# A change to a kernel

A Trainium2 kernel in raw Bass. Each change is traced through the code before it is run; then its result is given, and at the end why.

## The inputs

From the reference program:

~~~python
D_MODEL = 1024
BATCH = 1
SEQ = 256
DEPTH = 2
N_META = 16
HEAD_DIM = 64
A_Q_HEADS = D_MODEL // HEAD_DIM
A_KV_HEADS = A_Q_HEADS // 4
IDX_HEADS = 8
IDX_DIM = 64
B_HEADS = D_MODEL // HEAD_DIM
D_FF = 4 * D_MODEL
BLOCK = 128
TOPK_MAX = 256
ROPE_THETA = 10000.0
EPS = 1e-6
N_A = DEPTH // 2
N_B = DEPTH - N_A
A_Q_W = A_Q_HEADS * HEAD_DIM
A_KV_W = A_KV_HEADS * HEAD_DIM
IDX_Q_W = IDX_HEADS * IDX_DIM
A_SPLITS = (A_Q_W, A_Q_W + A_KV_W, A_Q_W + 2 * A_KV_W,
            A_Q_W + 2 * A_KV_W + IDX_Q_W, A_Q_W + 2 * A_KV_W + IDX_Q_W + IDX_DIM)
A_IN_W = A_SPLITS[-1] + IDX_HEADS
B_W = B_HEADS * HEAD_DIM
KV_IN_W = 2 * B_W + B_HEADS
N_MIXERS = 2
N_CONV_LAYERS = (DEPTH + N_MIXERS - 1) // N_MIXERS
N_ATTN_LAYERS = DEPTH // N_MIXERS
CONV_WIDTH = 3
ATT_HEADS = 8
ATT_HEAD_DIM = D_MODEL // (2 * ATT_HEADS)
Q_BLOCK = 128
PEER_HEADS = 8
PEER_KEYS = 128
PEER_N_EXPERTS = PEER_KEYS * PEER_KEYS
PEER_TOPK = 16
PEER_QK_DIM = 256
PEER_HALF = PEER_QK_DIM // 2
def setup_inputs(seed=0):
    out = dict(first_inputs(seed))
    for name, value in second_inputs(seed + 1).items():
        if name != "x":
            out[name + "_2"] = value
    return out
def setup_inputs(seed=0):
    import zlib
    import numpy as np
    out = dict(_drawn_inputs(seed))
    spreads = {}
    factors = {'a_q_gain': 8.0,
     'a_k_gain': 8.0,
     'kv_norm': 6.09,
     'kv_k_gain': 8.0,
     'b_q_gain': 8.0,
     'attn_subln_g_2': 23.29}
    for name, (base, spread) in spreads.items():
        noise = np.random.default_rng([zlib.crc32(name.encode()), seed]).standard_normal(out[name].shape)
        drawn = base * np.exp(spread * noise) if base else spread * noise
        out[name] = __import__('jax').numpy.asarray(drawn.astype(out[name].dtype))
    for name, factor in factors.items():
        out[name] = (out[name] * factor).astype(out[name].dtype)
    return out
~~~

## The kernel

This version passes the check below. Parts that the changes do not touch are left out, as marked.

~~~python
import math
from contextlib import ExitStack
import numpy as np
import concourse.bass as bass
from concourse import mybir
F32 = mybir.dt.float32
F32R = mybir.dt.float32r
U32 = mybir.dt.uint32
ALU = mybir.AluOpType
ACT = mybir.ActivationFunctionType
AX = mybir.AxisListType
P = 128
D = 1024
KC = D // P
SEQ = 256
N_META = 16
T = SEQ + N_META
FF = 4 * D
HD = 64
HEADS = 16
TILE_N = 512
# ... lines 22 to 25 left out
GONE = -3.0e38
TOPK = 64
# ... lines 28 to 35 left out
SLOTS = PEER_HEADS * PK
RING = 8
# ... lines 38 to 40 left out
ROWS = [(0, N_META), (N_META, P), (N_META + P, P)]
# ... lines 42 to 45 left out
G_F, G_BK, G_BV, G_BQ, G_BOUT = 23, 24, 26, 28, 30
# ... lines 47 to 50 left out
VEC = {}
def _vec_layout():
    at = 0
# ... lines 54 to 62 left out
    at = 0
# ... lines 64 to 69 left out
def build(nc, xT_in, w_stream, ada_w, tab_in, vec_in, alibi_in, subkeys, experts, lam_in, subln_in, out):
    ctx = ExitStack()
    with ctx:
        def sb(name, shape, dt=F32):
            return ctx.enter_context(nc.sbuf_tensor(name, shape, dt))
        def sem(name):
            return ctx.enter_context(nc.semaphore(name))
        def twin(name, shape, at):
            return nc.alloc_sbuf_tensor_at(name, shape, F32R, offset=at)
        at = -(-nc.sbuf_base // 32) * 32
# ... lines 80 to 83 left out
        at = -(-nc.sbuf_base // 32) * 32
        hT = sb("hT", [P, KC, T])
        hTl = twin("hTl", [P, KC, T], at)
        hTh = sb("hTh", [P, KC, T], F32R)
# ... lines 88 to 93 left out
        ident_r = sb("ident_r", [P, P], F32R)
        negsel_r = sb("negsel_r", [P, 16], F32R)
# ... lines 96 to 100 left out
        banks = [ctx.enter_context(nc.psum_tensor(f"bank{i}", [P, TILE_N], F32)) for i in range(8)]
        def carve(start):
            at = [start]
            def take(*shape, dt=F32):
                n = int(np.prod(shape))
                ap = arena[:, at[0]:at[0] + n]
                at[0] += n
                assert at[0] <= ARENA, at[0]
                if dt is U32:
                    ap = ap.bitcast(dt)
                if len(shape) == 1:
                    return ap
                names = "abcd"[:len(shape)]
                return ap.rearrange(f"p ({' '.join(names)}) -> p {' '.join(names)}",
                                    **{k: s for k, s in zip(names, shape)})
            take.at = at
            return take
# ... lines 118 to 125 left out
        ATT = first.at[0]
# ... lines 127 to 132 left out
        m = carve(ATT)
        qA = m(8, T)
        kA = m(2, T)
        vA = m(3, 256)
        wiA = m(16)
# ... lines 138 to 155 stand in the diff
        cth = arena_twin("cth", [P, T], m.at[0])
        m(T)
# ... lines 158 to 174 stand in the diff
        RINGN = RING * 2 * D
        g_ring = arena[:, 0:RINGN].rearrange("p (r n) -> p r n", r=RING)
        peer = carve(RINGN)
        pqT = peer(2, 2, SEQ)
        hrow = peer(2, D)
# ... lines 180 to 247 left out
        def vcol(name, i=0, n=1):
            at, _ = VEC[name]
            return vec[:, at + i:at + i + n]
        ident, ones = table("ident"), table("ones")
        causal = table("causal")
# ... lines 253 to 258 left out
        hn_hi, hn_split, kv_hi, kv_split = sem("hn_hi"), sem("hn_split"), sem("kv_hi"), sem("kv_split")
        ot_split, h1_hi, h1_split = sem("ot_split"), sem("h1_hi"), sem("h1_split")
        mod_hi, mod_split, zc_hi, zc_split = sem("mod_hi"), sem("mod_split"), sem("zc_hi"), sem("zc_split")
        lin_done = sem("lin_done")
        sq_ready, ss_ready, rt_ready, hn_ready = sem("sq_ready"), sem("ss_ready"), sem("rt_ready"), sem("hn_ready")
        res_done = sem("res_done")
        dve_seq, act_seq, pool_seq = sem("dve_seq"), sem("act_seq"), sem("pool_seq")
        ki_roped, wi_ready, qi_roped, v_ready = sem("ki_roped"), sem("wi_ready"), sem("qi_roped"), sem("v_ready")
        pair_sq, pair_ss, pair_rt, pair_done = sem("pair_sq"), sem("pair_ss"), sem("pair_rt"), sem("pair_done")
# ... lines 268 to 275 stand in the diff
        silu_done, ada_summed, ada_red, ada_ready = sem("silu_done"), sem("ada_summed"), sem("ada_red"), sem("ada_ready")
        mod_ready, xa_ready = sem("mod_ready"), sem("xa_ready")
        conv_copied, conv_z, conv_ready = sem("conv_copied"), sem("conv_z"), sem("conv_ready")
        xn_ready, mean_done, xc_done, sq2_done, var_done, rt2_done, ln_done = (
            sem("xn_ready"), sem("mean_done"), sem("xc_done"), sem("sq2_done"), sem("var_done"), sem("rt2_done"),
            sem("ln_done"))
        hrow_done, hrow_copied, pq_copied, sk_done, sc_copied = (
            sem("hrow_done"), sem("hrow_copied"), sem("pq_copied"), sem("sk_done"), sem("sc_copied"))
        ts_shift, ts_exp, idx_ready, gate_ready = sem("ts_shift"), sem("ts_exp"), sem("idx_ready"), sem("gate_ready")
        g_landed = [sem(f"g_landed{r}") for r in range(RING)]
        slot_used = [sem(f"slot_used{r}") for r in range(RING)]
        dot_done, diag_ready, f_copied, ft_done = (
            sem("dot_done"), sem("diag_ready"), sem("f_copied"), sem("ft_done"))
        d_qk, d_v, d_s, d_smd, d_nm, d_exp, d_ad, d_ptd, d_ptc, d_pvd, d_oc, d_sqd, d_ssd, d_rtd, d_on = (
            sem("d_qk"), sem("d_v"), sem("d_s"), sem("d_smd"), sem("d_nm"), sem("d_exp"), sem("d_ad"), sem("d_ptd"),
# ... lines 291 to 302 stand in the diff
        def _(sp):
            sp.dma_start(xT[:, :, :], xT_in).then_inc(x_landed, 16)
# ... lines 305 to 316 left out
        def _(pool):
# ... lines 318 to 377 left out
        def _(pe):
# ... lines 379 to 387 left out
            def chunk(g, c, dst, rhs, ready=None):
                pe.wait_ge(lo_done, CPT * g + c + 1)
                for kc in range(KC):
                    if ready:
                        ready(kc)
                    last = mm3(dst, wparts(g, kc, c * P, (c + 1) * P), rhs(kc), kc == 0, kc == KC - 1)
                last.then_inc(lin_done, 1)
            def rows(g, c0, n, dst, lhs, inc):
                pe.wait_ge(lo_done, CPT * g + -(-(c0 + n) // P))
                for kc in range(KC):
                    last = mm3(dst, lhs(kc), wparts(g, kc, c0, c0 + n), kc == 0, kc == KC - 1)
                if inc:
                    last.then_inc(lin_done, inc)
            def after(sem_, n):
                return lambda kc: pe.wait_ge(sem_, n + kc + 1)
            def norm_sums(i, n0):
                if i:
                    pe.wait_ge(ada_ready, i)
                for kc in range(KC):
                    pe.wait_ge(sq_ready, 8 * i + kc + 1)
# ... lines 408 to 477 stand in the diff
                        if g > g0:
                            pe.wait_ge(res_done, done0 + c + 1)
                        chunk(g, c, banks[c][:, 0:n], rhs)
            def mlp(layer, n0):
                n = T - n0
                g0 = G_W1[layer]
                rhs = parts(hTh, hTl, n0, T)
                def up(p, s, wait):
                    for c in range(CPT):
# ... lines 487 to 489 left out
                        for kc in range(KC):
                            if not wait and c == 0:
                                pe.wait_ge(hn_split, 8 * (1, 3)[layer] + kc + 1)
                            last = mm3(banks[c][:, 0:n], wparts(g0 + s, kc, c * P, (c + 1) * P), rhs(kc), kc == 0,
# ... lines 494 to 551 left out
            for n in range(2 * IDX_HEADS):
                r, h = 1 + n // IDX_HEADS, n % IDX_HEADS
                q0, nq = ROWS[r]
# ... lines 555 to 558 left out
                bank = banks[4 + n % 4][:, 0:w]
# ... lines 560 to 562 left out
            for n in range(4):
# ... lines 564 to 566 left out
                elif n == 1:
                    pe.wait_ge(v_ready, 3)
                elif n == 3:
# ... lines 570 to 572 left out
                    pair_sums(n)
                chunk(g, c + 1, banks[b + 1][:, 0:T], h_all)
            pair_sums(4)
            pe.wait_ge(pair_done, 5)
            attention(0)
            pe.wait_ge(ot_split, 6)
            out_proj(G_AOUT, T, h_all, 0)
            ada_reduce(0)
            norm_sums(1, 0)
            mlp(0, 0)
            ada_reduce(1)
# ... lines 584 to 586 left out
            for kc in range(KC):
                pe.wait_ge(kv_split, kc + 1)
                last = mm3(banks[0][0:16, 0:T], wparts(G_F, kc, 0, 16), kv_all(kc), kc == 0, kc == KC - 1)
            last.then_inc(lin_done, CPT)
# ... lines 591 to 609 left out
            for x in range(2):
                g = G_BV + x
                for half in range(2):
                    c0 = half * TILE_N // 2
                    for r, (q0, nq) in enumerate(ROWS):
                        if x and half == 0:
                            pe.wait_ge(v_ready, 3 + r + 1)
                        rows(g, c0, TILE_N // 2, banks[r][0:nq, c0:c0 + TILE_N // 2], parts(kvh, kvl, q0, q0 + nq),
                             ((0, 0, 2), (1, 0, 1))[half][r])
            pe.wait_ge(v_ready, 9)
            pe.wait_ge(hn_split, 24)
            normed_chunks(G_BQ, 8, SEQ, parts(hTh, hTl, N_META, T))
            pe.wait_ge(pair_done, 5 + 16)
# ... lines 623 to 629 stand in the diff
            mlp(1, N_META)
            ada_reduce(3)
            def layer_norm(i):
                if i == 0:
                    pe.wait_ge(ada_ready, 4)
                for kc in range(KC):
                    pe.wait_ge(xn_ready, (0, 16, 24, 40)[i] + kc + 1)
                    last = mm(banks[4][:, 0:SEQ], table("ones_mean"), xnT[:, kc], start=kc == 0, stop=kc == KC - 1)
                last.then_inc(mean_done, 1)
                for kc in range(KC):
                    pe.wait_ge(sq2_done, 8 * i + kc + 1)
                    last = mm(banks[5][:, 0:SEQ], table("ones_mean"), sq2T[:, kc], start=kc == 0, stop=kc == KC - 1)
                last.then_inc(var_done, 1)
            def peer_layer(layer):
                def slot(s):
                    t, r = s // SLOTS, s % RING
                    pe.wait_ge(diag_ready, 2 * SLOTS * layer + s + 1)
                    for b in range(2):
                        last = mm(banks[2 * t + b][:, :], diag[:, r], g_ring[:, r, D + b * TILE_N:D + (b + 1) * TILE_N],
# ... lines 649 to 743 left out
            def d_turn(n):
# ... lines 745 to 748 left out
                for kt in range(r + 1):
                    last = nc.tensor.transpose(banks[6 + n % 2][:, kt * P:(kt + 1) * P], d_a[:, n % 2, kt * P:(kt + 1) * P],
                                               ident)
                last.then_inc(d_ptd, 1)
            def d_values(n):
# ... lines 754 to 757 left out
                for kt in range(r + 1):
                    last = mm(banks[h // 4][:, (h % 4) * P:(h % 4 + 1) * P], d_at[:, n % 2, kt * P:(kt + 1) * P],
                              dv[:, kt, h * P:(h + 1) * P], start=kt == 0, stop=kt == r)
                last.then_inc(d_pvd, 1)
            N = len(items_d)
            for n in range(N + 3):
                if n < N:
                    d_scores(n)
                if 2 <= n < N + 2:
                    d_turn(n - 2)
                if n >= 3:
                    d_values(n - 3)
# ... lines 770 to 782 stand in the diff
                        pe.wait_ge(xn_ready, 24 + c + 1)
                    chunk(G_WO + x, c, banks[c][:, 0:SEQ], h2)
# ... lines 785 to 788 left out
        def _(act):
            af = nc.scalar.activation
            seq = [0]
            def link(ins):
                seq[0] += 1
                ins.then_inc(act_seq, 1)
                act.wait_ge(act_seq, seq[0])
# ... lines 796 to 808 left out
            def norm_squares(i, n0, chunks):
                for kc in chunks:
                    if i:
                        act.wait_ge(res_done, 8 * (i - 1) + kc + 1)
                    af(sqT[:, kc, n0:T], xT[:, kc, n0:T], ACT.Square).then_inc(sq_ready, 1)
# ... lines 814 to 818 left out
            def norm_root(i, n0):
                af(warm[:, :], vcol("eps", 0), ACT.Sqrt)
# ... lines 821 to 848 stand in the diff
                    act.wait_ge(h1_done, p * (2 * CPT) + (32 * layer + m + 1))
                    at = bass.ds(p * (2 * CPT) + m, 1)
                    nc.scalar.copy(h1h[:, at, 0:n], h1T[:, at, 0:n]).then_inc(h1_hi, 1)
# ... lines 852 to 891 left out
            def pair_root(n, w, scale, eps):
# ... lines 893 to 895 left out
                af(rt[:, n % 2, 0:w], banks[4 + (n % 2 if n < 5 else (n - 5) % 2)][:, 0:w], ACT.Sqrt, scale=scale,
                   bias=vcol("eps", eps)).then_inc(pair_rt, 1)
# ... lines 898 to 900 left out
            for r, (q0, nq) in enumerate(ROWS):
                act.wait_ge(lin_done, CPT * G_KV + (3, 4, 4)[r])
                src = banks[2][0:nq, 0:256] if r == 0 else banks[3][:, 256 * (r - 1):256 * r]
# ... lines 904 to 907 left out
            for n in range(2 * IDX_HEADS):
# ... lines 909 to 912 left out
                af(reluA[:, n % 2, 0:w], banks[4 + n % 4][:, 0:w], ACT.Relu).then_inc(logit_relu, 1)
            for n in range(1, 5):
                g, c = G_Q + (n - 1) // 2, 2 * ((n - 1) % 2)
                if n >= 2:
                    pair_root(n - 1, T, 1.0 / HD, 0)
                pair_squares(n, g, c, Q_BANK[n - 1])
                split_hi(g + 1, c)
# ... lines 920 to 926 stand in the diff
            hi_parts(hTh, hT, 0, T, hn_ready, hn_hi, 8)
# ... lines 928 to 931 left out
            hi_parts(hTh, hT, 0, T, hn_ready, hn_hi, 24)
# ... lines 933 to 951 left out
            for x in range(2):
                split_hi(G_BV + x + 1, 0, 2)
                split_hi(G_BV + x + 1, 1, 2)
                for r, (q0, nq) in enumerate(ROWS):
# ... lines 956 to 958 left out
                        split_hi(G_BV + x + 1, 3, CPT)
# ... lines 960 to 966 stand in the diff
            hi_parts(hTh, hT, N_META, T, hn_ready, hn_hi, 32)
# ... lines 968 to 970 left out
            def layer_norm(i):
                for kc in range(KC):
                    act.wait_ge(xc_done, 8 * i + kc + 1)
                    af(sq2T[:, kc], xnT[:, kc], ACT.Square).then_inc(sq2_done, 1)
# ... lines 975 to 1071 left out
            for n in range(N + 2):
                if n < N:
                    r, h = items_d[n]
                    w = (r + 1) * P
                    for p in range(2):
# ... lines 1077 to 1080 left out
                        af(d_p[:, k % 4, 0:w], d_sm[:, k % 4, 0:w], ACT.Exp, bias=d_nmx[:, k:k + 1],
                           accum_out=d_sum[:, k:k + 1]).then_inc(d_exp, 1)
                if n >= 2:
# ... lines 1084 to 1090 left out
                    if h == A_HEADS - 1:
                        act.wait_ge(d_pvd, x + 1)
                        for b in range(2):
                            nc.scalar.copy(d_o[:, r, b * TILE_N:(b + 1) * TILE_N], banks[b][:, :]).then_inc(d_oc, 1)
            for r in range(2):
                act.wait_ge(d_oc, 2 * r + 2)
                af(d_o2[:, r], d_o[:, r], ACT.Square).then_inc(d_sqd, 1)
            for r in range(2):
                act.wait_ge(d_ssd, r + 1)
# ... lines 1100 to 1106 stand in the diff
            split_his(G_WO + 2)
            layer_norm(2)
# ... lines 1109 to 1112 left out
        def _(dve):
            v = nc.vector
            seq = [0]
            def link(ins):
                seq[0] += 1
                ins.then_inc(dve_seq, 1)
                dve.wait_ge(dve_seq, seq[0])
            def mark(ins):
                seq[0] += 1
                ins.then_inc(dve_seq, 1)
            def settle():
                dve.wait_ge(dve_seq, seq[0])
            def split_lo(g, c, p=0):
                dve.wait_ge(hi_done, p * (2 * CPT) + (CPT * g + c + 1))
                cols = slice(c * P, (c + 1) * P)
# ... lines 1128 to 1132 left out
            def lo_part(dst, src, hi, hi_sem, n, done):
                dve.wait_ge(hi_sem, n)
                v.tensor_tensor(dst, src, hi.bitcast(F32), ALU.subtract).then_inc(done, 1)
# ... lines 1136 to 1146 left out
            def turned_lo(n, q0, nq, b):
                src = banks[6 + b][:, :].rearrange("p (c q) -> p c q", c=4)[:, :, 0:nq]
                piece = slice(4 * b, 4 * b + 4)
                lo_part(hTl[:, piece, q0:q0 + nq], src, hTh[:, piece, q0:q0 + nq], ot_copied, n + 1, ot_split)
            def rope(a, b, out_a, out_b, done):
# ... lines 1152 to 1158 left out
                v.tensor_tensor(out_b, rope_t[:, 2], rope_t[:, 3], ALU.add).then_inc(done, 1)
            def residual(g0, n0, last_of_tile):
                for x in range(2):
                    for g in range(g0 + x * last_of_tile, g0 + (x + 1) * last_of_tile - 1):
                        split_los(g + 1)
                    for c in range(CPT):
                        g = g0 + x * last_of_tile + last_of_tile - 1
                        dve.wait_ge(lin_done, CPT * g + c + 1)
# ... lines 1167 to 1232 stand in the diff
                    return h1T[:, bass.ds(p * (2 * CPT) + m, 1), 0:n].rearrange("p a n -> p (a n)")
                def hidden_lo(p, m):
                    at = bass.ds(p * (2 * CPT) + m, 1)
                    flat = lambda a: a[:, at, 0:n].rearrange("p a n -> p (a n)")
                    lo_part(flat(h1l), hidden(p, m), flat(h1h), h1_hi, p * (2 * CPT) + (32 * layer + m + 1), h1_split)
                def two(p, s, before):
# ... lines 1239 to 1283 left out
            for n in range(2 * IDX_HEADS):
# ... lines 1285 to 1289 left out
                before = scoreA[:, r - 1, 0:w] if h else causal[:, T - w:T]
                v.scalar_tensor_tensor(scoreA[:, r - 1, 0:w], reluA[:, n % 2, 0:w], wiA[:, 8 * (r - 1) + h:8 * (r - 1) + h + 1],
                                       before, ALU.mult, ALU.add).then_inc(logit_used, 1)
            dve.wait_ge(logit_used, 2 * IDX_HEADS)
            for n in range(1, 5):
                if n < 3:
                    split_lo(4, 2 * n - 2)
# ... lines 1297 to 1307 stand in the diff
            squares(0, T)
            residual(G_W2[0], 0, 4)
            ada_add(1)
            norm_scale(2, 0, [(kvT, kvh, kvl, "kv_norm", 0, kv_hi, kv_split, 0), (hT, hTh, hTl, "attn_norm", 8, hn_hi, hn_split, 16)])
            split_los(G_BK)
            dve.wait_ge(fz_done, 1)
            link(v.tensor_scalar(fz[0:16, 3], fz[0:16, 0], 0.0, None, ALU.min))
# ... lines 1315 to 1319 left out
            def chunk_norms(g0, n0, w, gain, dst):
                for x in range(8):
# ... lines 1322 to 1325 left out
                    link(v.reciprocal(rinv[:, 1, 0:w], rt[:, n % 2, 0:w]))
                    v.scalar_tensor_tensor(dst[:, x], banks[x % CPT][:, 0:w], vcol(gain), rinv[:, 1, 0:w], ALU.mult,
                                           ALU.mult).then_inc(pair_done, 1)
            chunk_norms(G_BK, 0, T, "gain_bk", kB)
            split_los(G_BV + 1)
# ... lines 1331 to 1338 stand in the diff
            squares(1, SEQ)
            residual(G_W2[1], N_META, 4)
            dve.wait_ge(ada_ready, 3)
            def modulate_chunk(i, dst, c):
                v.tensor_scalar(dst[:, c, 0:SEQ], x2[:, c], adaM[:, i, 8 + c:9 + c], adaM[:, i, c:c + 1], ALU.mult,
                                ALU.add).then_inc(mod_ready, 1)
            def modulate_lo(i, dst, c):
                lo_part(hTl[:, c, 0:SEQ], dst[:, c, 0:SEQ], hTh[:, c, 0:SEQ], mod_hi, 8 * i + c + 1, mod_split)
            def layer_norm(i, dst=None):
# ... lines 1348 to 1354 left out
                scaled = []
# ... lines 1356 to 1558 left out
            for r in range(2):
                dve.wait_ge(d_sqd, r + 1)
                v.tensor_reduce(d_ss[:, r], heads(d_o2[:, r]), AX.X, ALU.add).then_inc(d_ssd, 1)
            for r in range(2):
                dve.wait_ge(d_rtd, r + 1)
                link(v.reciprocal(d_ri[:, r], d_rt[:, r]))
                link(v.tensor_tensor(heads(d_o[:, r]), heads(d_o[:, r]),
                                     d_ri[:, r].unsqueeze(2).to_broadcast([P, A_HEADS, P]), ALU.mult))
# ... lines 1567 to 1573 stand in the diff
            layer_norm(3)
def _chunked(a):
    a = np.asarray(a).reshape(-1, KC, P)
    return a.transpose(2, 0, 1).reshape(P, -1)
def _tiles(w):
    k, n = w.shape
    w = w.reshape(k // D, KC, P, n // TILE_N, TILE_N)
    return w.transpose(3, 0, 2, 1, 4).reshape(-1, P, KC, TILE_N)
def _constants():
    tab = np.zeros((P, N_TAB), np.float32)
    def put(name, a):
        at, n = TAB[name]
        tab[:a.shape[0], at:at + n] = a
    part = np.arange(P)
# ... lines 1588 to 1592 left out
    inv = np.float32(1.0) / (np.float32(10000.0) ** (np.arange(0, HD, 2, dtype=np.float32) / np.float32(HD)))
# ... lines 1594 to 1634 left out
        at, n = VEC[name]
# ... lines 1636 to 1641 left out
    for name, src in (("gain_q", "a_q_gain"), ("gain_k", "a_k_gain")):
# ... lines 1643 to 1672 left out
~~~

## The check

Each version is built for the chip and then run in the instruction-level simulator with its race detector on. The run must end, and the outputs must be finite and agree with the reference within bounds. A version can fail by a data race, a semaphore race, a deadlock, NaN or inf, wrong values, a read of memory that it has not written, or a refusal by the build. The simulator fills memory that was never written with NaN and refuses most reads of bytes that still belong to an earlier tile.

## Change 1, to the kernel above

~~~diff
--- before.py
+++ after.py
@@ -138,18 +138,22 @@
         maskA = m(2, T)
         top8 = m(8)
         scoreA = m(2, T)
-        att_oA = carve(m.at[0])(3, D)
+        after_mask = m.at[0]
         qiA = m(4, T)
         kiA = m(2, T)
         reluA = m(2, T)
         rope_t = m(4, T)
         pairn = m(2, T)
         sq_pair = m(2, 2, T)
+        m = carve(after_mask)
+        ptA = [m(1, HEADS, N_META), m(2, HEADS, P), m(3, HEADS, P)]
+        smA, pA = m(2, 4, T), m(2, 4, T)
+        after_a = m.at[0]
         m = carve(ATT)
-        att_oB = carve(ATT)(3, D)
         kvl = arena_twin("kvl", [P, KC, T], m.at[0])
         kvT = m(KC, T)
-        m = carve(ATT + 3 * D)
+        m = carve(ATT)
+        smB, pB = m(2, 4, T), m(2, 4, T)
         kB = m(8, T)
         qB = m(8, SEQ)
         cT = m(T)
@@ -158,17 +162,12 @@
         ctl = arena_twin("ctl", [P, T], m.at[0])
         m(T)
         vB = m(3, D)
-        att_o = [att_oA, att_oB]
-        m = carve(m.at[0])
-        att_sm = m(4, T)
-        att_p = m(4, T)
-        att_pt = m(2, 3 * P)
-        att_mx = m(3, 16)
-        att_nmx = m(3, 16)
-        att_sum = m(3, 16)
-        att_rs = m(3, 16)
+        ptB = m(2, 3, 4, P)
         kvh = arena_twin("kvh", [P, KC, T], m.at[0])
         m(KC, T)
+        att_sm, att_p = [smA, smB], [pA, pB]
+        m = carve(max(after_a, m.at[0]))
+        att_mx, att_nmx, att_sum, att_rs = m(2, 4), m(2, 4), m(2, 4), m(2, 4)
         m = carve(FIRST)
         sq_k = m(2, T)
         fz = m(4, T)
@@ -268,8 +267,9 @@
         logit_done, logit_relu, logit_used = sem("logit_done"), sem("logit_relu"), sem("logit_used")
         ident_ready = sem("ident_ready")
         s_done, sm_done, nmx_done, exp_done = sem("s_done"), sem("sm_done"), sem("nmx_done"), sem("exp_done")
-        pt_done, pt_copied, pv_done = sem("pt_done"), sem("pt_copied"), sem("pv_done")
-        o_copied, ot_done, ot_copied = sem("o_copied"), sem("ot_done"), sem("ot_copied")
+        p_scaled, pt_done, pt_copied, pt_copied2, pv_done = (
+            sem("p_scaled"), sem("pt_done"), sem("pt_copied"), sem("pt_copied2"), sem("pv_done"))
+        ot_done, ot_copied = sem("ot_done"), sem("ot_copied")
         relu_done, h1_done = sem("relu_done"), sem("h1_done")
         fz_done, fln_done, c_ready = sem("fz_done"), sem("fln_done"), sem("c_ready")
         ada_landed = [sem(f"ada_landed{s}") for s in range(2)]
@@ -291,12 +291,21 @@
             sem("d_ptc"), sem("d_pvd"), sem("d_oc"), sem("d_sqd"), sem("d_ssd"), sem("d_rtd"), sem("d_on"))
         lam_sum, lam_exp = sem("lam_sum"), sem("lam_exp")
         out_done = sem("out_done")
-        items_a = [(r, i) for r in range(3) for i in range(HEADS)]
-        items_b = [(r, i) for r in (1, 2) for i in range(HEADS)]
-        items_all = [(0, n, r, i) for n, (r, i) in enumerate(items_a)] + [(1, n, r, i) for n, (r, i) in enumerate(items_b)]
+        quads = [[(r, x) for r in range(3) for x in range(4)], [(r, x) for r in (1, 2) for x in range(4)]]
+        N_QUADS = [len(q) for q in quads]
+        def before(layer, n, count):
+            return sum(count(r) for r, x in (quads[0] + quads[1])[:n + N_QUADS[0] * layer])
+        def quad_no(layer, n):
+            return n + N_QUADS[0] * layer
+        def turns(layer, n):
+            return before(layer, n, lambda r: r + 1)
+        def copies(layer, n):
+            return before(layer, n, lambda r: min(r + 1, 2))
+        def copies2(layer, n):
+            return before(layer, n, lambda r: int(r == 2))
+        def outs(layer, n):
+            return 2 * quads[0][n][0] + 1 if layer == 0 else 6 + n
         items_d = [(r, h) for r in range(2) for h in range(A_HEADS)]
-        def head_of(layer, i):
-            return (i % 4) * 4 + i // 4 if layer == 0 else i
         Q_BANK = (0, 2, 6, 0)
         block = ctx.enter_context(nc.Block())
         @block.sync
@@ -408,70 +417,91 @@
                     last = mm(banks[4][:, 0:T - n0], ones[:, 0:P], sqT[:, kc, n0:T], start=kc == 0, stop=kc == KC - 1)
                 last.then_inc(ss_ready, 1)
             def attention(layer):
-                items = items_a if layer == 0 else items_b
-                base = 0 if layer == 0 else len(items_a)
-                tiles0 = 0 if layer == 0 else 3
+                N = N_QUADS[layer]
                 def scores(n):
-                    r, i = items[n]
+                    r, x = quads[layer][n]
                     q0, nq = ROWS[r]
                     w = q0 + nq
-                    if n >= 4 or layer:
-                        pe.wait_ge(sm_done, base + n - 3)
-                    bank = banks[2 + n % 4][0:nq, 0:w]
+                    at = quad_no(layer, n)
                     if layer == 0:
-                        j, g = i // 4, slice(32 * (i % 4), 32 * (i % 4) + 32)
-                        mm(bank, qA[g, 2 * j, q0:w], kA[g, 0, 0:w], start=True, stop=False)
-                        mm(bank, qA[g, 2 * j + 1, q0:w], kA[g, 1, 0:w], start=False, stop=True).then_inc(s_done, 1)
+                        for half in range(2):
+                            for b in range(4):
+                                if n and half == 0:
+                                    pe.wait_ge(sm_done, 4 * (at - 1) + b + 1)
+                                g = slice(32 * b, 32 * b + 32)
+                                last = mm(banks[b][0:nq, 0:w], qA[g, 2 * x + half, q0:w], kA[g, half, 0:w], start=half == 0,
+                                          stop=half == 1)
+                                if half:
+                                    last.then_inc(s_done, 1)
                     else:
-                        g = slice(64 * (i % 2), 64 * (i % 2) + 64)
-                        mm(bank, qB[g, i // 2, q0 - N_META:w - N_META], kB[g, i // 2, 0:w], start=True, stop=False)
-                        for part in (cth, ctl):
-                            mm(bank, part[0:16, q0:w], ident_r[0:16, i:i + 1].to_broadcast([16, w]), start=False, stop=False)
-                            last = mm(bank, negsel_r[0:16, i:i + 1].to_broadcast([16, nq]), part[0:16, 0:w], start=False,
-                                      stop=part is ctl)
-                        last.then_inc(s_done, 1)
+                        for b in range(4):
+                            if n:
+                                pe.wait_ge(sm_done, 4 * (at - 1) + b + 1)
+                            g = slice(64 * (b % 2), 64 * (b % 2) + 64)
+                            mm(banks[b][0:nq, 0:w], qB[g, 2 * x + b // 2, q0 - N_META:w - N_META], kB[g, 2 * x + b // 2, 0:w],
+                               start=True, stop=False)
+                        for b in range(4):
+                            h = 4 * x + b
+                            for part in (cth, ctl):
+                                last = mm(banks[b][0:nq, 0:w], negsel_r[0:16, h:h + 1].to_broadcast([16, nq]), part[0:16, 0:w],
+                                          start=False, stop=part is ctl)
+                            last.then_inc(s_done, 1)
                 def turn(n):
-                    r, i = items[n]
+                    r, x = quads[layer][n]
                     q0, nq = ROWS[r]
-                    pe.wait_ge(exp_done, base + n + 1)
-                    if n >= 2 or layer:
-                        pe.wait_ge(pt_copied, base + n - 1)
+                    at = quad_no(layer, n)
+                    pe.wait_ge(p_scaled, 4 * at + 4)
                     for kt in range(r + 1):
                         k0, nk = ROWS[kt]
-                        last = nc.tensor.transpose(banks[6 + n % 2][0:nk, kt * P:kt * P + nq],
-                                                   att_p[0:nq, n % 4, k0:k0 + nk], ident[0:nq, 0:nq])
-                    last.then_inc(pt_done, 1)
-                def values(n):
-                    r, i = items[n]
-                    q0, nq = ROWS[r]
-                    pe.wait_ge(pt_copied, base + n + 1)
-                    if i == 0 and (r != items[0][0] or layer):
-                        pe.wait_ge(o_copied, tiles0 + r - items[0][0])
-                    h = head_of(layer, i)
-                    for kt in range(r + 1):
-                        nk = ROWS[kt][1]
-                        v = vA[0:nk, kt, (h // 4) * HD:(h // 4 + 1) * HD] if layer == 0 else vB[0:nk, kt, h * HD:(h + 1) * HD]
-                        last = mm(banks[h // 8][0:nq, (h % 8) * HD:(h % 8 + 1) * HD], att_pt[0:nk, n % 2, kt * P:kt * P + nq],
-                                  v, start=kt == 0, stop=kt == r)
+                        if n and kt < 2:
+                            pe.wait_ge(pt_copied, copies(layer, n - 1) + min(kt + 1, copies(layer, n) - copies(layer, n - 1)))
+                        elif n and copies2(layer, n):
+                            pe.wait_ge(pt_copied2, copies2(layer, n))
+                        for b in range(4):
+                            last = nc.tensor.transpose(banks[4 + kt][0:nk, b * P:b * P + nq],
+                                                       att_p[layer][0:nq, n % 2, b, k0:k0 + nk], ident[0:nq, 0:nq])
+                        last.then_inc(pt_done, 1)
+                def copied(n):
+                    pe.wait_ge(pt_copied, copies(layer, n + 1))
+                    if copies2(layer, n + 1):
+                        pe.wait_ge(pt_copied2, copies2(layer, n + 1))
+                def values_a(r):
+                    nq = ROWS[r][1]
+                    for u in range(2):
+                        if r or u:
+                            pe.wait_ge(ot_split, 2 * r + u)
+                        for g in (2 * u, 2 * u + 1):
+                            for par in range(2):
+                                dst = banks[7][64 * par:64 * par + 64, :].rearrange("p (u h q) -> p u h q", u=2, h=2)
+                                for kt in range(r + 1):
+                                    nk = ROWS[kt][1]
+                                    rhs = ptA[r].rearrange("p k (g h a) q -> p k g a h q", g=4, h=2)[0:nk, kt, g, par, :, 0:nq]
+                                    last = mm(dst[:, g % 2, :, 0:nq], vA[0:nk, kt, g * HD:(g + 1) * HD], rhs, start=kt == 0,
+                                              stop=kt == r)
+                        last.then_inc(pv_done, 1)
+                def values_b(n):
+                    r, x = quads[1][n]
+                    nq = ROWS[r][1]
+                    pe.wait_ge(ot_split, outs(1, n))
+                    for b in range(4):
+                        h = 4 * x + b
+                        for kt in range(r + 1):
+                            nk = ROWS[kt][1]
+                            at = (b // 2) * P
+                            last = mm(banks[7][64 * (b % 2):64 * (b % 2) + 64, at:at + nq], vB[0:nk, kt, h * HD:(h + 1) * HD],
+                                      ptB[0:nk, n % 2, kt, b, 0:nq], start=kt == 0, stop=kt == r)
                     last.then_inc(pv_done, 1)
-                N = len(items)
-                for n in range(N + 3):
+                for n in range(N + 2):
                     if n < N:
                         scores(n)
-                    if 2 <= n < N + 2:
-                        turn(n - 2)
-                    if n >= 3:
-                        values(n - 3)
-                for x, r in enumerate(range(items[0][0], 3)):
-                    q0, nq = ROWS[r]
-                    pe.wait_ge(o_copied, tiles0 + x + 1)
-                    if x:
-                        pe.wait_ge(ot_split, 2 * (tiles0 + x))
-                    for c in range(KC):
-                        last = nc.tensor.transpose(banks[6 + c // 4][:, (c % 4) * P:(c % 4) * P + nq],
-                                                   att_o[layer][0:nq, r, c * P:(c + 1) * P], ident[0:nq, 0:nq])
-                        if c % 4 == 3:
-                            last.then_inc(ot_done, 1)
+                    if 1 <= n < N + 1:
+                        turn(n - 1)
+                    if n >= 2:
+                        copied(n - 2)
+                        if layer:
+                            values_b(n - 2)
+                        elif quads[0][n - 2][1] == 3:
+                            values_a(quads[0][n - 2][0])
             def out_proj(g0, n, rhs, done0):
                 for g in (g0, g0 + 1):
                     for c in range(CPT):
@@ -623,7 +653,7 @@
             pe.wait_ge(c_ready, 1)
             pe.wait_ge(ident_ready, 2)
             attention(1)
-            pe.wait_ge(ot_split, 10)
+            pe.wait_ge(ot_split, 14)
             out_proj(G_BOUT, SEQ, parts(hTh, hTl, N_META, T), 16)
             ada_reduce(2)
             norm_sums(3, N_META)
@@ -770,13 +800,13 @@
             for r in range(2):
                 pe.wait_ge(d_on, r + 1)
                 if r:
-                    pe.wait_ge(ot_split, 12)
+                    pe.wait_ge(ot_split, 16)
                 for c in range(KC):
                     last = nc.tensor.transpose(banks[6 + c // 4][:, (c % 4) * P:(c % 4 + 1) * P],
                                                d_o2[:, r, c * P:(c + 1) * P], ident)
                     if c % 4 == 3:
                         last.then_inc(ot_done, 1)
-            pe.wait_ge(ot_split, 14)
+            pe.wait_ge(ot_split, 18)
             for x in range(2):
                 for c in range(CPT):
                     if x:
@@ -821,28 +851,45 @@
                 act.wait_ge(ss_ready, i + 1)
                 af(rt[:, 0, 0:T - n0], banks[4][:, 0:T - n0], ACT.Sqrt, scale=1.0 / D,
                    bias=vcol("eps", 0)).then_inc(rt_ready, 1)
-            def copy_turned(layer):
-                n = 0 if layer == 0 else 6
-                for r in ((0, 1, 2) if layer == 0 else (1, 2)):
+            def attention(layer):
+                N = N_QUADS[layer]
+                def out_hi(n):
+                    r, x = quads[layer][n]
                     q0, nq = ROWS[r]
-                    for b in range(2):
-                        act.wait_ge(ot_done, n + 1)
-                        src = banks[6 + b][:, :].rearrange("p (c q) -> p c q", c=4)[:, :, 0:nq]
-                        nc.scalar.copy(hTh[:, 4 * b:4 * b + 4, q0:q0 + nq], src).then_inc(ot_copied, 1)
-                        n += 1
-            def attention(layer):
-                items = items_a if layer == 0 else items_b
-                base = 0 if layer == 0 else len(items_a)
-                for n in range(len(items)):
-                    if n < len(items):
-                        r, i = items[n]
+                    if layer == 0:
+                        units = [(2 * r + u, slice(4 * u, 4 * u + 4)) for u in range(2)] if x == 3 else []
+                    else:
+                        units = [(outs(1, n), slice(2 * x, 2 * x + 2))]
+                    for unit, piece in units:
+                        act.wait_ge(pv_done, unit + 1)
+                        src = banks[7][:, :].rearrange("p (c q) -> p c q", c=4)[:, 0:4 - 2 * layer, 0:nq]
+                        nc.scalar.copy(hTh[:, piece, q0:q0 + nq], src).then_inc(ot_copied, 1)
+                for n in range(N + 2):
+                    if n < N:
+                        r, x = quads[layer][n]
                         q0, nq = ROWS[r]
                         w = q0 + nq
-                        act.wait_ge(nmx_done, base + n + 1)
-                        if n >= 4:
-                            act.wait_ge(pt_done, base + n - 3)
-                        af(att_p[0:nq, n % 4, 0:w], att_sm[0:nq, n % 4, 0:w], ACT.Exp, scale=HD ** -0.5 if layer == 0 else 1.0,
-                           bias=att_nmx[0:nq, r, i:i + 1], accum_out=att_sum[0:nq, r, i:i + 1]).then_inc(exp_done, 1)
+                        act.wait_ge(nmx_done, quad_no(layer, n) + 1)
+                        if n >= 2:
+                            act.wait_ge(pt_done, turns(layer, n - 1))
+                        for b in range(4):
+                            af(att_p[layer][0:nq, n % 2, b, 0:w], att_sm[layer][0:nq, n % 2, b, 0:w], ACT.Exp,
+                               scale=HD ** -0.5 if layer == 0 else 1.0, bias=att_nmx[0:nq, n % 2, b:b + 1],
+                               accum_out=att_sum[0:nq, n % 2, b:b + 1]).then_inc(exp_done, 1)
+                    if 1 <= n < N + 1:
+                        r, x = quads[layer][n - 1]
+                        nq = ROWS[r][1]
+                        if layer and n >= 3:
+                            act.wait_ge(pv_done, outs(1, n - 3) + 1)
+                        for kt in range(min(r + 1, 2)):
+                            nk = ROWS[kt][1]
+                            act.wait_ge(pt_done, turns(layer, n - 1) + kt + 1)
+                            src = banks[4 + kt][0:nk, :].rearrange("p (b q) -> p b q", b=4)[:, :, 0:nq]
+                            dst = (ptB[0:nk, (n - 1) % 2, kt, :, 0:nq] if layer else
+                                   ptA[r].rearrange("p k (g j) q -> p k g j q", g=4)[0:nk, kt, :, x, 0:nq])
+                            nc.scalar.copy(dst, src).then_inc(pt_copied, 1)
+                    if n >= 2:
+                        out_hi(n - 2)
             def relus(layer, n):
                 g0 = G_W1[layer]
                 def hidden_hi(p, m):
@@ -920,7 +967,6 @@
                 split_hi(g + 1, c + 1)
             pair_root(4, T, 1.0 / HD, 0)
             attention(0)
-            copy_turned(0)
             split_his(G_AOUT + 1)
             last_tile(G_AOUT + 1, 1, 0)
             norm_root(1, 0)
@@ -960,7 +1006,6 @@
                     nc.scalar.copy(vB[0:nq, r, x * TILE_N:(x + 1) * TILE_N], banks[r][0:nq, :]).then_inc(v_ready, 1)
             chunk_roots(G_BQ, 8, SEQ, 1.0, 1)
             attention(1)
-            copy_turned(1)
             split_his(G_BOUT + 1)
             last_tile(G_BOUT + 1, 3, N_META)
             norm_root(3, N_META)
@@ -1100,7 +1145,7 @@
                 af(d_rt[:, r], d_ss[:, r], ACT.Sqrt, scale=1.0 / P, bias=vcol("eps", 2)).then_inc(d_rtd, 1)
             for r in range(2):
                 for b in range(2):
-                    act.wait_ge(ot_done, 10 + 2 * r + b + 1)
+                    act.wait_ge(ot_done, 2 * r + b + 1)
                     src = banks[6 + b][:, :].rearrange("p (c q) -> p c q", c=4)
                     nc.scalar.copy(hTh[:, 4 * b:4 * b + 4, r * P:(r + 1) * P], src).then_inc(ot_copied, 1)
             split_his(G_WO + 1)
@@ -1167,66 +1212,80 @@
                         k = CPT * x + c
                         v.tensor_tensor(xT[:, k, n0:T], banks[c][:, 0:T - n0], xT[:, k, n0:T], ALU.add).then_inc(res_done, 1)
                         split_lo(g + 1, c)
-            def select_keys(r):
+            def select_round(r):
                 w = sum(ROWS[r])
                 s = scoreA[:, r - 1, 0:w]
-                for _ in range(TOPK // 8):
-                    link(v.max(top8, s))
-                    link(v.match_replace(s, top8, s, GONE))
+                link(v.max(top8, s))
+                link(v.match_replace(s, top8, s, GONE))
+            def keys_selected(r):
+                w = sum(ROWS[r])
+                s = scoreA[:, r - 1, 0:w]
                 link(v.tensor_scalar(maskA[:, r - 1, 0:w], s, GONE / 2, NEG, ALU.is_gt, ALU.mult))
                 link(v.tensor_tensor(maskA[:, r - 1, 0:w], maskA[:, r - 1, 0:w], causal[:, T - w:T], ALU.add))
             def attention(layer):
-                items = items_a if layer == 0 else items_b
-                base = 0 if layer == 0 else len(items_a)
-                for n in range(len(items) + 3):
-                    if layer == 0 and n == HEADS + 8:
-                        select_keys(2)
-                    if n < len(items):
-                        r, i = items[n]
-                        q0, nq = ROWS[r]
-                        w = q0 + nq
-                        dve.wait_ge(s_done, base + n + 1)
-                        if n >= 4:
-                            dve.wait_ge(exp_done, base + n - 3)
-                        bias = maskA[:, r - 1, 0:w] if layer == 0 and r else causal[0:nq, T - w if r else T - P:(T - P + N_META) if r == 0 else T]
-                        v.tensor_tensor_reduce(att_sm[0:nq, n % 4, 0:w], banks[2 + n % 4][0:nq, 0:w], bias, 1.0, -3.0e38,
-                                               ALU.add, ALU.max, att_mx[0:nq, r, i:i + 1]).then_inc(sm_done, 1)
-                        dve.wait_ge(sm_done, base + n + 1)
-                        v.tensor_scalar(att_nmx[0:nq, r, i:i + 1], att_mx[0:nq, r, i:i + 1],
-                                        -(HD ** -0.5) if layer == 0 else -1.0, None, ALU.mult).then_inc(nmx_done, 1)
-                    if 2 <= n < len(items) + 2:
-                        x = n - 2
-                        r, i = items[x]
-                        nq = ROWS[r][1]
-                        dve.wait_ge(pt_done, base + x + 1)
-                        if x >= 2 or layer:
-                            dve.wait_ge(pv_done, base + x - 1)
-                        nk = P if r else N_META
-                        cols = r * P + nq
-                        v.tensor_copy(att_pt[0:nk, x % 2, 0:cols], banks[6 + x % 2][0:nk, 0:cols]).then_inc(pt_copied, 1)
-                    if n >= 3:
-                        x = n - 3
-                        r, i = items[x]
-                        nq = ROWS[r][1]
-                        if i == HEADS - 1:
-                            dve.wait_ge(pv_done, base + x + 1)
-                            link(v.reciprocal(att_rs[0:nq, r], att_sum[0:nq, r]))
-                            for b in range(2):
-                                inv = att_rs[0:nq, r]
-                                if layer == 0:
-                                    inv = inv.rearrange("p (j g) -> p g j", g=4)[:, 2 * b:2 * b + 2]
-                                    inv = inv.unsqueeze(3).to_broadcast([nq, 2, 4, HD])
-                                    dst = att_o[layer][0:nq, r, b * TILE_N:(b + 1) * TILE_N].rearrange("p (g j d) -> p g j d", g=2, j=4)
-                                    src = banks[b][0:nq, :].rearrange("p (g j d) -> p g j d", g=2, j=4)
-                                else:
-                                    inv = inv[:, 8 * b:8 * b + 8].unsqueeze(2).to_broadcast([nq, 8, HD])
-                                    dst = att_o[layer][0:nq, r, b * TILE_N:(b + 1) * TILE_N].rearrange("p (h d) -> p h d", h=8)
-                                    src = banks[b][0:nq, :].rearrange("p (h d) -> p h d", h=8)
-                                ins = v.tensor_tensor(dst, src, inv, ALU.mult)
-                                if b == 0:
-                                    mark(ins)
-                                else:
-                                    ins.then_inc(o_copied, 1)
+                N = N_QUADS[layer]
+                def masked(n):
+                    r, x = quads[layer][n]
+                    q0, nq = ROWS[r]
+                    w = q0 + nq
+                    at = quad_no(layer, n)
+                    if layer == 0 and r:
+                        bias = maskA[:, r - 1, 0:w]
+                    elif r:
+                        bias = causal[:, T - w:T]
+                    else:
+                        bias = causal[0:nq, T - P:(T - P + N_META)]
+                    for b in range(4):
+                        dve.wait_ge(s_done, 4 * at + b + 1)
+                        v.tensor_tensor_reduce(att_sm[layer][0:nq, n % 2, b, 0:w], banks[b][0:nq, 0:w], bias, 1.0, -3.0e38,
+                                               ALU.add, ALU.max, att_mx[0:nq, n % 2, b:b + 1]).then_inc(sm_done, 1)
+                    dve.wait_ge(sm_done, 4 * at + 4)
+                    v.tensor_scalar(att_nmx[0:nq, n % 2], att_mx[0:nq, n % 2],
+                                    -(HD ** -0.5) if layer == 0 else -1.0, None, ALU.mult).then_inc(nmx_done, 1)
+                def turned(n):
+                    r, x = quads[layer][n]
+                    nq = ROWS[r][1]
+                    if r < 2:
+                        return
+                    if layer and n >= 2:
+                        dve.wait_ge(pv_done, outs(1, n - 2) + 1)
+                    dve.wait_ge(pt_done, turns(layer, n) + 3)
+                    src = banks[6][:, :].rearrange("p (b q) -> p b q", b=4)
+                    dst = ptB[:, n % 2, 2] if layer else ptA[2].rearrange("p k (g j) q -> p k g j q", g=4)[:, 2, :, x]
+                    v.tensor_copy(dst, src).then_inc(pt_copied2, 1)
+                def scaled(n):
+                    r, x = quads[layer][n]
+                    q0, nq = ROWS[r]
+                    w = q0 + nq
+                    dve.wait_ge(exp_done, 4 * quad_no(layer, n) + 4)
+                    link(v.reciprocal(att_rs[0:nq, n % 2], att_sum[0:nq, n % 2]))
+                    for b in range(4):
+                        p = att_p[layer][0:nq, n % 2, b, 0:w]
+                        v.tensor_scalar(p, p, att_rs[0:nq, n % 2, b:b + 1], None, ALU.mult).then_inc(p_scaled, 1)
+                def out_lo(n):
+                    r, x = quads[layer][n]
+                    q0, nq = ROWS[r]
+                    if layer == 0:
+                        units = [(2 * r + u, slice(4 * u, 4 * u + 4)) for u in range(2)] if x == 3 else []
+                    else:
+                        units = [(outs(1, n), slice(2 * x, 2 * x + 2))]
+                    for unit, piece in units:
+                        src = banks[7][:, :].rearrange("p (c q) -> p c q", c=4)[:, 0:4 - 2 * layer, 0:nq]
+                        lo_part(hTl[:, piece, q0:q0 + nq], src, hTh[:, piece, q0:q0 + nq], ot_copied, unit + 1, ot_split)
+                for n in range(N + 2):
+                    if n < N:
+                        masked(n)
+                    if n >= 2:
+                        turned(n - 2)
+                    if 1 <= n < N + 1:
+                        scaled(n - 1)
+                    if n >= 2:
+                        out_lo(n - 2)
+                    if layer == 0 and n < 7:
+                        select_round(2)
+                        if n == 6:
+                            select_round(2)
+                            keys_selected(2)
             def squares(layer, n):
                 g0 = G_W1[layer]
                 def hidden(p, m):
@@ -1297,11 +1356,11 @@
                     split_lo(4, 2 * n - 1)
                 pair_norm(n, Q_BANK[n - 1], "gain_q", qA[:, 2 * n - 2], qA[:, 2 * n - 1])
                 if n == 2:
-                    select_keys(1)
+                    for _ in range(TOPK // 8):
+                        select_round(1)
+                    keys_selected(1)
             split_los(5)
             attention(0)
-            for n in range(6):
-                turned_lo(n, *ROWS[n // 2], n % 2)
             residual(G_AOUT, 0, 1)
             ada_add(0)
             norm_scale(1, 0, [(hT, hTh, hTl, "mlp_norm", 0, hn_hi, hn_split, 8)])
@@ -1331,8 +1390,6 @@
             split_los(G_BV + 2)
             chunk_norms(G_BQ, 8, SEQ, "gain_bq", qB)
             attention(1)
-            for n in range(4):
-                turned_lo(6 + n, *ROWS[1 + n // 2], n % 2)
             residual(G_BOUT, N_META, 1)
             ada_add(2)
             norm_scale(3, N_META, [(hT, hTh, hTl, "mlp_norm", 8, hn_hi, hn_split, 24)])
@@ -1567,7 +1624,7 @@
                 v.tensor_tensor(heads(d_o2[:, r]), heads(d_o[:, r]),
                                 sublns.unsqueeze(1).to_broadcast([P, A_HEADS, P]), ALU.mult).then_inc(d_on, 1)
             for n in range(4):
-                turned_lo(10 + n, n // 2 * P, P, n % 2)
+                turned_lo(14 + n, n // 2 * P, P, n % 2)
             mixer_residual(2, G_WO)
             layer_norm(2, hf)
             peer_layer(1)
~~~

### Trace

**Step 1, hunks in order.**
- Arena: att_o removed. ptA, smA and pA go after scoreA, over qiA..sq_pair. smB and pB go at ATT, kB moves, ptB is added, kvh moves, and the small stats use two slots.
- Semaphores: p_scaled and pt_copied2 new, o_copied removed.
- Helpers: quads, turns, copies, copies2, outs.
- PE attention: scores in banks 0-3, transposes in 4-6, values straight into bank 7 transposed. The query-side c term is dropped.
- PE constants: ot_split 14, 16, 18.
- ACT: exp, copies of banks 4/5, hTh from bank 7; copy_turned goes. ot_done is now 2r+b+1.
- DVE: key selection in rounds, masked, turned, scaled, out_lo; turned_lo at 14+n.

**Step 2, arena overlays.** Offsets from after_mask: qiA 0-1088, kiA to 1632, reluA to 2176, rope_t to 3264, pairn to 3808, sq_pair to 4896. New: ptA[0] 0-256, ptA[1] to 4352, ptA[2] to 10496, smA to 12672, pA to 14848. Is an index buffer still being read when ptA is written? ACT's first copy waits on `pt_done`, a PE transpose issued after every logit and pair sum and behind `pe.wait_ge(pair_done, 5)`. DVE's reads of reluA and rope_t precede its own masked ops, which the same chain waits for. scoreA and maskA lie below after_mask, so late selection is safe.

Layer B: kvl/kvT occupy ATT..+2176, exactly smB. kB starts at +4352, so it does not touch kvl while BK/BV still read it. smB is first written after `s_done` of layer 1, which follows all kvl matmuls on PE. kvh sits after ptB, with no overlap with vB, kB or qB.

Space: layer A ends at ATT+4600+14848 = ATT+19448, plus 32 words of stats. ARENA and ATT are in left-out lines, so the total cannot be formed. The peer carve starts its buffers at 16384 and goes past 19456, so an arena of this scale exists.

**Step 3, head mapping, layer 0.** Scores use group b and `qA[g, 2 * x + half]`. The old item had i%4=b and i//4=x, hence head 4b+x. ptA is written at `[0:nk, kt, :, x, 0:nq]` with "(g j)", giving head 4b+x. values_a reads "(g h a)", head 4g+2h+par, with vA of KV head g. The output is at partitions 64·par, column block 2(g%2)+h, so chunk 2g+h: the plain head-major layout. Unit u covers chunks 4u..4u+3, as `piece` says.

Layer 1: head 4x+b uses qB chunk 2x+b//2, rows 64(b%2), and lands in columns (b//2)·P, chunk 2x+b//2. This agrees.

**Step 4, the dropped c term.** Does softmax change? The removed matmul added c at the query, the same number along a whole row, masked keys included. The row max is subtracted and the sum normalises, so it cancels. The key term stays through negsel with cth and ctl.

**Step 5, PSUM groups.** Scores: layer 0 opens one group in each of four banks, start on half 0, same row group on half 1. Layer 1 opens four groups in four banks. No second start hits an open group. Bank 7: each (g, par) group runs its kt loop to the end before the next start. The Trainium skill's PSUM page says that a first matmul clears bits over bank × quadrants, not data, so finished neighbours survive. GpSimd touches no bank here, and lo_part has one PSUM input.

The output at partition 64 with 64 columns is a legal column tile; whether `mm` recasts its operands is in left-out lines. ptA and vA are declared F32.

**Step 6, bank reuse.** Banks 0-3: quad n on bank b waits `sm_done` 4(at-1)+b+1. For n=0, pair_done 5 (layer 0) or 21 (layer 1) covers the earlier readers.

Banks 4/5: n=4 (r=1 after r=0): copies(4)=4, copies(3)=3, so kt=0 waits 4 and kt=1 waits 3+min(2,1)=4; bank 5 had no earlier reader here. n=5: copies(5)=6, kt=0 waits 5, kt=1 waits 6, the previous copies of banks 4 and 5.

Bank 6: n=9 waits copies2=1; layer 1 n=4 waits 4, met by layer 0's four; n=5 waits 5.

Bank 7: values_a(0) u=1 waits ot_split 1, values_a(1) u=0 waits 2; values_b(0) waits 6, values_b(7) waits 13. DVE's lo_part waits ot_copied, so with PE's `ot_split` waits ACT and DVE never read bank 7 together. All guarded.

**Step 7, slots of two.** smA/smB slot n%2: masked(n) follows scaled(n-2), which waited exp_done of n-2; that covers att_nmx too. att_sum: exp(n) waits nmx_done, issued after the linked reciprocal of n-2. att_p: exp(n) waits turns(n-1), meaning quad n-2 is transposed. att_rs: reciprocal(n) waits exp(n), hence pt_done of n-2, hence p_scaled of n-2. ptB: ACT at n≥3 waits pv_done outs(n-3)+1, and turned(n) waits outs(n-2)+1; both name the quad that last used the slot.

Same-engine read-after-write, which the Trainium skill warns about, is met by the sm_done wait before nmx and by `link` on the reciprocal.

**Step 8, deadlock.** Middle trip n: PE scores(n) needs sm of n-1. DVE masked(n) follows, then turned(n-2) needs turn(n-2) from PE's previous trip, and scaled(n-1) needs exp(n-1) from ACT's previous trip. PE turn(n-1) then runs. copied(n-2) needs ACT's copies from trip n-1 and DVE's turned(n-2), issued before scaled(n-1). values_a u=1 needs out_hi and out_lo in trip n, and both engines reach them without further PE work. Last trip n=N+1 runs only values, turned(N-1) and outputs. No cycle.

**Step 9, counts.** ot_copied and ot_split: 6 in layer 0, 8 in layer 1, so 14. PE waits 6, 14, 16, 18; turned_lo(14+n) waits 15..18. ot_done is now incremented only in the differential layer, 1..4, as `2 * r + b + 1` asks. pt_copied is ACT's alone and pt_copied2 DVE's alone, so no wait mixes sources.

**Step 10, selection.** n=0..6 give seven rounds plus one at n=6, eight = TOPK//8. maskA[1] is finished by link at n=6 and first used by masked(8). r=1 is done before attention.

**Step 11, names.** `before` is assigned in DVE's function, which makes a local there; turns, copies and copies2 close over build's own function. Removed items_a, items_all and att_o have no printed use left; left-out lines cannot be checked.

**Step 12, weighing.** No printed line yields a fault. The riskiest new access is bank 7, shared by all value groups, closed by `pe.wait_ge(ot_split, ...)`. What remains open includes the ARENA assertion, whose limit is unseen. The forecast is a pass.

Verdict before the run: it passes the check (chance of passing: 84 in 100).

### Result

The version passed the check. It also gave the right result on a Trainium2 chip.

## Why change 1 passed

A near version failed with a data race:

~~~text
PsumBankConflict: PSUM bank conflict (core 0): Activation READ(bank7) and the earlier PE WRITE(bank7) both use PSUM bank 7, partitions 0-31, and nothing orders them: the earlier instruction is PE instruction #629 and engine Activation is only synchronized with PE instructions through #628.
Prior Instruction I-3310 :  PE Matmult out=[dt.float32@bank7_set+256:[[512, 64], [128, 2], [1, 16]]] in=[dt.float32@arena_set+12984:[[28672, 16], [32, 2], [1, 16]], dt.float32@arena_set+11104:[[28672, 16], [1, 64]]] start_tensor_calc=True stop_tensor_calc=True tile_size=(32, 64) tile_position=(0, 0) 
[cut]
~~~

From that version to this one (the hunks that bear on the fault; 7 others are left out):

~~~diff
--- before.py
+++ after.py
@@ -303,5 +305,5 @@
             return before(layer, n, lambda r: int(r == 2))
         def outs(layer, n):
-            return n if layer == 0 else 3 * 4 + n
+            return 2 * quads[0][n][0] + 1 if layer == 0 else 6 + n
         items_d = [(r, h) for r in range(2) for h in range(A_HEADS)]
         Q_BANK = (0, 2, 6, 0)
@@ -464,31 +466,27 @@
                     if copies2(layer, n + 1):
                         pe.wait_ge(pt_copied2, copies2(layer, n + 1))
-                def open_half(unit):
-                    if unit % N_OUTS >= 2 or unit >= 3 * 4:
-                        pe.wait_ge(ot_split, unit - 1)
-                N_OUTS = 3 * 4
                 def values_a(r):
                     nq = ROWS[r][1]
-                    for g in range(4):
-                        unit = 4 * r + g
-                        open_half(unit)
-                        for par in range(2):
-                            for kt in range(r + 1):
-                                nk = ROWS[kt][1]
-                                rhs = ptA[r].rearrange("p k (g h a) q -> p k g a h q", g=4, h=2)[0:nk, kt, g, par, :, 0:nq]
+                    for u in range(2):
+                        if r or u:
+                            pe.wait_ge(ot_split, 2 * r + u)
+                        for g in (2 * u, 2 * u + 1):
+                            for par in range(2):
                                 dst = banks[7][64 * par:64 * par + 64, :].rearrange("p (u h q) -> p u h q", u=2, h=2)
-                                last = mm(dst[:, g % 2, :, 0:nq], vA[0:nk, kt, g * HD:(g + 1) * HD], rhs, start=kt == 0,
-                                          stop=kt == r)
+                                for kt in range(r + 1):
+                                    nk = ROWS[kt][1]
+                                    rhs = ptA[r].rearrange("p k (g h a) q -> p k g a h q", g=4, h=2)[0:nk, kt, g, par, :, 0:nq]
+                                    last = mm(dst[:, g % 2, :, 0:nq], vA[0:nk, kt, g * HD:(g + 1) * HD], rhs, start=kt == 0,
+                                              stop=kt == r)
                         last.then_inc(pv_done, 1)
                 def values_b(n):
                     r, x = quads[1][n]
                     nq = ROWS[r][1]
-                    unit = outs(1, n)
-                    open_half(unit)
+                    pe.wait_ge(ot_split, outs(1, n))
                     for b in range(4):
                         h = 4 * x + b
                         for kt in range(r + 1):
                             nk = ROWS[kt][1]
-                            at = (n % 2) * 256 + (b // 2) * P
+                            at = (b // 2) * P
                             last = mm(banks[7][64 * (b % 2):64 * (b % 2) + 64, at:at + nq], vB[0:nk, kt, h * HD:(h + 1) * HD],
                                       ptB[0:nk, n % 2, kt, b, 0:nq], start=kt == 0, stop=kt == r)
@@ -860,11 +858,11 @@
                     q0, nq = ROWS[r]
                     if layer == 0:
-                        units = [(4 * r + g, g) for g in range(4)] if x == 3 else []
+                        units = [(2 * r + u, slice(4 * u, 4 * u + 4)) for u in range(2)] if x == 3 else []
                     else:
-                        units = [(outs(1, n), x)]
-                    for unit, g in units:
+                        units = [(outs(1, n), slice(2 * x, 2 * x + 2))]
+                    for unit, piece in units:
                         act.wait_ge(pv_done, unit + 1)
-                        src = banks[7][:, :].rearrange("p (u h q) -> p u h q", u=2, h=2)[:, unit % 2, :, 0:nq]
-                        nc.scalar.copy(hTh[:, 2 * g:2 * g + 2, q0:q0 + nq], src).then_inc(ot_copied, 1)
+                        src = banks[7][:, :].rearrange("p (c q) -> p c q", c=4)[:, 0:4 - 2 * layer, 0:nq]
+                        nc.scalar.copy(hTh[:, piece, q0:q0 + nq], src).then_inc(ot_copied, 1)
                 for n in range(N + 2):
                     if n < N:
@@ -1269,11 +1267,10 @@
                     q0, nq = ROWS[r]
                     if layer == 0:
-                        units = [(4 * r + g, g) for g in range(4)] if x == 3 else []
+                        units = [(2 * r + u, slice(4 * u, 4 * u + 4)) for u in range(2)] if x == 3 else []
                     else:
-                        units = [(outs(1, n), x)]
-                    for unit, g in units:
-                        src = banks[7][:, :].rearrange("p (u h q) -> p u h q", u=2, h=2)[:, unit % 2, :, 0:nq]
-                        lo_part(hTl[:, 2 * g:2 * g + 2, q0:q0 + nq], src, hTh[:, 2 * g:2 * g + 2, q0:q0 + nq], ot_copied,
-                                unit + 1, ot_split)
+                        units = [(outs(1, n), slice(2 * x, 2 * x + 2))]
+                    for unit, piece in units:
+                        src = banks[7][:, :].rearrange("p (c q) -> p c q", c=4)[:, 0:4 - 2 * layer, 0:nq]
+                        lo_part(hTl[:, piece, q0:q0 + nq], src, hTh[:, piece, q0:q0 + nq], ot_copied, unit + 1, ot_split)
                 for n in range(N + 2):
                     if n < N:
~~~

The riskiest place is bank 7. PE writes the value products there, then ACT copies them to `hTh` and DVE subtracts. The rule comes from the Trainium skill's PSUM page, and the message names the bank and the partitions: two engines must not use the same bank and quadrant at the same time, even at disjoint columns.

The near version split the bank into two halves and let PE run ahead. `open_half` waited only from unit 2 on, for `ot_split` at unit - 1. Unit 1 therefore had no wait, and PE could write half 1 while ACT read half 0 of unit 0. The message fits: the write is at `bank7_set+256`, in two runs of sixteen columns, at tile position (0, 0), which is an odd group, par 0, of row tile 0; group 1 is the first of these. ACT was ordered only through #628, likely the last matmul of unit 0, so that #629 opens unit 1. The later waits cover the readers only up to unit - 2, the last one of the same half, so they do not order the newest reader of the other half either.

Here a unit is two groups in layer 0 and one quad in layer 1, `pv_done` comes once after each unit, and the next unit starts behind `pe.wait_ge(ot_split, 2 * r + u)` or `pe.wait_ge(ot_split, outs(1, n))`. `ot_split` rises after DVE's subtraction, which itself waits for ACT's `ot_copied`. So PE, ACT and DVE take bank 7 in turn. Six units in layer 0 and eight in layer 1 give the waits 6 and 14.

The trace in hindsight. The forecast was right. Step 6 decided it: bank 7 is guarded by `ot_split` 1, 2, 6 and 13 at the places it names, which recount correctly, and it gives the ACT/DVE order through `ot_copied`. 

Two points lean on unseen lines. Step 2's "goes past 19456" is not printed: `pqT` and `hrow` end at 16384 + 1024 + 2048 = 19456. Step 5 left open whether `mm` recasts its operands.

The result settles that the arena fits, that `mm` accepts these operands, and step 11's doubt over uses of removed names. The chip run also gave the right result.

To carry over. When PSUM output of one engine is split into halves of a bank so that the writer can run ahead of a reading engine, check that the writer waits for the readers of the whole bank and quadrant, because disjoint columns do not separate them.
